# Weight preparation for the last gate matrix, split out as a generator and interleaved with the previous slice's seven block products

A Trainium2 kernel in Tile, reviewed for correctness before it was run.

## The reference

~~~python
import jax, jax.numpy as jnp
from jax import lax
import numpy as np
D_MODEL = 1024
BATCH = 1
SEQ = 1024
DEPTH = 1
DEC_BATCH = 8
DEC_SEQ = 8
PAST_LEN = 512
PAGE_SIZE = 128
HEAD_DIM = 64
RW_DIM = D_MODEL // 4
RW_HEADS = RW_DIM // HEAD_DIM
W_LORA = 64
A_LORA = 64
G_LORA = 128
RW_PROJ = 3 * RW_DIM + W_LORA + A_LORA + G_LORA
CONV_DIM = D_MODEL // 4
CONV_GROUPS = CONV_DIM // HEAD_DIM
CONV_K = 3
SB_DIM = D_MODEL // 2
SB_HEADS = SB_DIM // HEAD_DIM
SB_BIAS_INIT = -8.0
MIX_DIM = RW_DIM + CONV_DIM + SB_DIM
IN_COLS = RW_PROJ + 3 * CONV_DIM + 3 * SB_DIM
D_FF = 4 * D_MODEL
PLE_DIM = 256
Q_BLOCK = 128
RMS_EPS = 1e-6
GN_EPS = 64e-5
kernel_name = 'hybrid_rwkv7_shortconv_stickbreak_step'
def rmsnorm(x, g):
    xf = x.astype(jnp.float32)
    y = xf * lax.rsqrt(jnp.mean(xf * xf, axis=-1, keepdims=True) + RMS_EPS)
    return (y * g).astype(x.dtype)
def wkv7_scan(r, decay, k, v, a_vec, b_vec, s0):
    def step(s, inp):
        r_t, w_t, k_t, v_t, a_t, b_t = inp
        sa = jnp.einsum('bhvk,bhk->bhv', s, a_t)
        s = (s * w_t[:, :, None, :] + sa[..., None] * b_t[:, :, None, :]
             + v_t[..., None] * k_t[:, :, None, :])
        y = jnp.einsum('bhvk,bhk->bhv', s, r_t)
        return s, y
    xs = tuple(jnp.moveaxis(t, 1, 0) for t in (r, decay, k, v, a_vec, b_vec))
    s_final, ys = lax.scan(step, s0, xs)
    return jnp.moveaxis(ys, 0, 1), s_final
def rwkv7_mixer(proj, prev_row, s0, lw):
    B, T, _ = proj.shape
    f32 = jnp.float32
    proj = proj.astype(f32)
    prev = jnp.concatenate([prev_row.astype(f32)[:, None], proj[:, :-1]], axis=1)
    xs = proj + (prev - proj) * lw['mu_shift']
    cuts = [RW_DIM, 2 * RW_DIM, 3 * RW_DIM, 3 * RW_DIM + W_LORA, 3 * RW_DIM + W_LORA + A_LORA]
    r, k, v, dw, da, dg = jnp.split(xs, cuts, axis=-1)
    w_log = -jax.nn.softplus(-(lw['w0'] + jnp.tanh(dw) @ lw['w2'])) - 0.5
    decay = jnp.exp(-jnp.exp(w_log))
    a = jax.nn.sigmoid(lw['a0'] + da @ lw['a2'])
    g = jax.nn.sigmoid(dg) @ lw['g2']
    hs = lambda t: t.reshape(B, T, RW_HEADS, HEAD_DIM)
    kk = hs(k * lw['k_k'])
    kk = kk * lax.rsqrt(jnp.sum(kk * kk, axis=-1, keepdims=True) + 1e-12)
    k = k * (1.0 + (a - 1.0) * lw['k_a'])
    rh, kh, vh, ah = hs(r), hs(k), hs(v), hs(a)
    y, s_fin = wkv7_scan(rh, hs(decay), kh, vh, -kk, kk * ah, s0.astype(f32))
    mu = jnp.mean(y, axis=-1, keepdims=True)
    var = jnp.mean(jnp.square(y - mu), axis=-1, keepdims=True)
    yn = ((y - mu) * lax.rsqrt(var + GN_EPS)).reshape(B, T, RW_DIM) * lw['gn_w'] + lw['gn_b']
    bonus = jnp.sum(rh * kh * lw['r_k'], axis=-1, keepdims=True) * vh
    out = (yn + bonus.reshape(B, T, RW_DIM)) * g
    return out, s_fin, proj[:, -1]
def short_conv_mixer(pb, pc, px, conv_prev, conv_w):
    T = px.shape[1]
    u = pc * px
    ext = jnp.concatenate([conv_prev.astype(u.dtype), u], axis=1)
    y = conv_w[0] * ext[:, 0:T]
    for j in range(1, CONV_K):
        y = y + conv_w[j] * ext[:, j:j + T]
    return pb * y, ext[:, -(CONV_K - 1):]
def stick_breaking(q, k, v, past_len, bias):
    B, T, H, d = q.shape
    S = k.shape[1]
    qb = Q_BLOCK if T % Q_BLOCK == 0 else T
    nb = T // qb
    scale = d ** -0.5
    kf = k.astype(jnp.float32)
    vf = v.astype(jnp.float32)
    bias_f = bias.astype(jnp.float32)[None, :, None, None]
    k_pos = jnp.arange(S)
    q_blocks = jnp.moveaxis(q.reshape(B, nb, qb, H, d), 1, 0)
    q_pos_blocks = (past_len + jnp.arange(T)).reshape(nb, qb)
    def block(args):
        q_blk, q_pos = args
        z = jnp.einsum('bqhd,bkhd->bhqk', q_blk.astype(jnp.float32), kf) * scale + bias_f
        mask = k_pos[None, :] < q_pos[:, None]
        log_beta = jnp.where(mask, jax.nn.log_sigmoid(z), -jnp.inf)
        log_keep = jnp.where(mask, jax.nn.log_sigmoid(-z), 0.0)
        later = lax.cumsum(log_keep, axis=3, reverse=True) - log_keep
        wts = jnp.exp(log_beta + later)
        return jnp.einsum('bhqk,bkhd->bqhd', wts, vf)
    out = lax.map(block, (q_blocks, q_pos_blocks))
    return jnp.moveaxis(out, 0, 1).reshape(B, T, H, d).astype(q.dtype)
def decoder_layer(x, p, past_len, shift_prev, wkv_prev, conv_prev, k_past, v_past, lw):
    B, T, _ = x.shape
    h = rmsnorm(x, lw['g_mix'])
    proj = h @ lw['w_in']
    p_rw, p_cv, p_sb = jnp.split(proj, [RW_PROJ, RW_PROJ + 3 * CONV_DIM], axis=-1)
    o_rw, wkv_new, shift_new = rwkv7_mixer(p_rw, shift_prev, wkv_prev, lw)
    cb, cc, cx = jnp.split(p_cv, 3, axis=-1)
    o_cv, conv_new = short_conv_mixer(cb, cc, cx, conv_prev, lw['conv_w'])
    q, k, v = [t.reshape(B, T, SB_HEADS, HEAD_DIM) for t in jnp.split(p_sb, 3, axis=-1)]
    q = rmsnorm(q, lw['q_gain'])
    k = rmsnorm(k, lw['k_gain'])
    if k_past is None:
        k_all, v_all = k, v
    else:
        k_all = jnp.concatenate([k_past.astype(k.dtype), k], axis=1)
        v_all = jnp.concatenate([v_past.astype(v.dtype), v], axis=1)
    o_sb = stick_breaking(q, k_all, v_all, past_len, lw['sb_bias']).reshape(B, T, SB_DIM)
    mixed = jnp.concatenate([o_rw.astype(x.dtype), o_cv.astype(x.dtype), o_sb.astype(x.dtype)], axis=-1)
    x = x + mixed @ lw['w_out']
    h2 = rmsnorm(x, lw['g_mlp'])
    x = x + jnp.square(jax.nn.relu(h2 @ lw['w_up'])) @ lw['w_down']
    gate = jax.nn.sigmoid(rmsnorm(x, lw['g_ple']) @ lw['w_ple_gate'])
    x = x + gate * (p @ lw['w_ple_proj'])
    return (x, k, v, wkv_new.astype(wkv_prev.dtype), shift_new.astype(shift_prev.dtype),
            conv_new.astype(conv_prev.dtype))
def gather_past(cache_l, page_table):
    pages = cache_l[page_table]
    b, n, ps, hh, d = pages.shape
    return pages.reshape(b, n * ps, hh, d)
def run_trunk(x, p, past_len, shift, wkv, conv, cache_k, cache_v, page_table, params):
    ks, vs, wkvs, shifts, convs = [], [], [], [], []
    for l in range(DEPTH):
        lw = {name: arr[l] for name, arr in params.items()}
        if cache_k is None:
            k_past, v_past = None, None
        else:
            k_past = gather_past(cache_k[l], page_table)
            v_past = gather_past(cache_v[l], page_table)
        x, k_new, v_new, wkv_new, shift_new, conv_new = decoder_layer(
            x, p[l], past_len, shift[l], wkv[l], conv[l], k_past, v_past, lw)
        ks.append(k_new)
        vs.append(v_new)
        wkvs.append(wkv_new)
        shifts.append(shift_new)
        convs.append(conv_new)
    return (x, jnp.stack(ks), jnp.stack(vs), jnp.stack(wkvs), jnp.stack(shifts), jnp.stack(convs))
def setup_inputs(seed: int = 0) -> dict:
    key = jax.random.key(seed)
    keys = iter(jax.random.split(key, 48))
    f32 = jnp.float32
    def nrm(shape, scale=1.0):
        return jax.random.normal(next(keys), shape, f32) * scale
    n_pages = PAST_LEN // PAGE_SIZE
    n_phys = (DEC_BATCH * n_pages * 5) // 4
    page_table = jax.random.permutation(next(keys), n_phys)[:DEC_BATCH * n_pages]
    page_table = page_table.reshape(DEC_BATCH, n_pages).astype(jnp.int32)
    return {
        'x_prompt': nrm((BATCH, SEQ, D_MODEL)),
        'x_sample': nrm((DEC_BATCH, DEC_SEQ, D_MODEL)),
        'cache_k': nrm((DEPTH, n_phys, PAGE_SIZE, SB_HEADS, HEAD_DIM)),
        'cache_v': nrm((DEPTH, n_phys, PAGE_SIZE, SB_HEADS, HEAD_DIM)),
        'state_wkv': nrm((DEPTH, DEC_BATCH, RW_HEADS, HEAD_DIM, HEAD_DIM), 0.5),
        'state_shift': nrm((DEPTH, DEC_BATCH, RW_PROJ)),
        'state_conv': nrm((DEPTH, DEC_BATCH, CONV_K - 1, CONV_DIM)),
        'page_table': page_table,
        'p_prompt': nrm((DEPTH, BATCH, SEQ, PLE_DIM)),
        'p_sample': nrm((DEPTH, DEC_BATCH, DEC_SEQ, PLE_DIM)),
        'g_mix': 1.0 + nrm((DEPTH, D_MODEL), 0.1),
        'w_in': nrm((DEPTH, D_MODEL, IN_COLS), D_MODEL ** -0.5),
        'mu_shift': jax.random.uniform(next(keys), (DEPTH, RW_PROJ), f32, 0.0, 1.0),
        'w0': nrm((DEPTH, RW_DIM), 0.5) - 1.0,
        'w2': nrm((DEPTH, W_LORA, RW_DIM), 0.5 * W_LORA ** -0.5),
        'a0': nrm((DEPTH, RW_DIM), 0.5),
        'a2': nrm((DEPTH, A_LORA, RW_DIM), A_LORA ** -0.5),
        'g2': nrm((DEPTH, G_LORA, RW_DIM), G_LORA ** -0.5),
        'k_k': 1.0 + nrm((DEPTH, RW_DIM), 0.1),
        'k_a': 1.0 + nrm((DEPTH, RW_DIM), 0.1),
        'r_k': nrm((DEPTH, RW_HEADS, HEAD_DIM), 0.1),
        'gn_w': 1.0 + nrm((DEPTH, RW_DIM), 0.1),
        'gn_b': nrm((DEPTH, RW_DIM), 0.01),
        'conv_w': nrm((DEPTH, CONV_K, CONV_DIM), CONV_K ** -0.5),
        'q_gain': 1.0 + nrm((DEPTH, HEAD_DIM), 0.1),
        'k_gain': 1.0 + nrm((DEPTH, HEAD_DIM), 0.1),
        'sb_bias': SB_BIAS_INIT + nrm((DEPTH, SB_HEADS), 0.1),
        'w_out': nrm((DEPTH, MIX_DIM, D_MODEL), MIX_DIM ** -0.5),
        'g_mlp': 1.0 + nrm((DEPTH, D_MODEL), 0.1),
        'w_up': nrm((DEPTH, D_MODEL, D_FF), D_MODEL ** -0.5),
        'w_down': nrm((DEPTH, D_FF, D_MODEL), D_FF ** -0.5),
        'g_ple': 1.0 + nrm((DEPTH, D_MODEL), 0.1),
        'w_ple_gate': nrm((DEPTH, D_MODEL, D_MODEL), D_MODEL ** -0.5),
        'w_ple_proj': nrm((DEPTH, PLE_DIM, D_MODEL), PLE_DIM ** -0.5),
    }
def reference(x_prompt, x_sample, cache_k, cache_v, state_wkv, state_shift, state_conv, page_table,
              p_prompt, p_sample, g_mix, w_in, mu_shift, w0, w2, a0, a2, g2, k_k, k_a, r_k,
              gn_w, gn_b, conv_w, q_gain, k_gain, sb_bias, w_out, g_mlp, w_up, w_down, g_ple,
              w_ple_gate, w_ple_proj):
    params = dict(g_mix=g_mix, w_in=w_in, mu_shift=mu_shift, w0=w0, w2=w2, a0=a0, a2=a2, g2=g2,
                  k_k=k_k, k_a=k_a, r_k=r_k, gn_w=gn_w, gn_b=gn_b, conv_w=conv_w,
                  q_gain=q_gain, k_gain=k_gain, sb_bias=sb_bias, w_out=w_out, g_mlp=g_mlp,
                  w_up=w_up, w_down=w_down, g_ple=g_ple, w_ple_gate=w_ple_gate,
                  w_ple_proj=w_ple_proj)
    dt = x_prompt.dtype
    shift0 = jnp.zeros((DEPTH, BATCH, RW_PROJ), dt)
    wkv0 = jnp.zeros((DEPTH, BATCH, RW_HEADS, HEAD_DIM, HEAD_DIM), dt)
    conv0 = jnp.zeros((DEPTH, BATCH, CONV_K - 1, CONV_DIM), dt)
    (y_prompt, k_prompt, v_prompt, wkv_prompt, shift_prompt, conv_prompt) = run_trunk(
        x_prompt, p_prompt, 0, shift0, wkv0, conv0, None, None, None, params)
    (y_sample, k_sample, v_sample, wkv_sample, shift_sample, conv_sample) = run_trunk(
        x_sample, p_sample, PAST_LEN, state_shift, state_wkv, state_conv,
        cache_k, cache_v, page_table, params)
    return (y_prompt, y_sample, k_prompt, v_prompt, wkv_prompt, shift_prompt, conv_prompt,
            k_sample, v_sample, wkv_sample, shift_sample, conv_sample)
_drawn_inputs = setup_inputs
def setup_inputs(seed=0):
    import zlib
    import numpy as np
    out = dict(_drawn_inputs(seed))
    spreads = {}
    factors = {'cache_k': 6.051,
     'cache_v': 4.938,
     'gn_b': 23.275,
     'q_gain': 8.0,
     'sb_bias': 8.0,
     'g_ple': 4.864}
    for name, (base, spread) in spreads.items():
        noise = np.random.default_rng([zlib.crc32(name.encode()), seed]).standard_normal(out[name].shape)
        drawn = base * np.exp(spread * noise) if base else spread * noise
        out[name] = __import__('jax').numpy.asarray(drawn.astype(out[name].dtype))
    for name, factor in factors.items():
        out[name] = (out[name] * factor).astype(out[name].dtype)
    return out
~~~

## The kernel before

This version passed the check below.

Parts that the change does not touch are left out, as marked.

~~~python
import itertools
import math
from contextlib import ExitStack
import concourse.bass as bass
import concourse.tile as tile
from concourse import mybir
from concourse._compat import with_exitstack
from concourse.masks import make_identity
import concourse._compat as _compat
def _warn_once_fixed(msg, *args, **kwargs):
    kwargs.pop("level", None)
_compat.warn_once_per_call_stack = _warn_once_fixed
_compat.log.warn_once_per_call_stack = _warn_once_fixed
bass.log.warn_once_per_call_stack = _warn_once_fixed
F32 = mybir.dt.float32
F32R = mybir.dt.float32r
I32 = mybir.dt.int32
AF = mybir.ActivationFunctionType
ALU = mybir.AluOpType
AX = mybir.AxisListType
PSUM = bass.MemoryType.PSUM
DRAM = bass.MemoryType.DRAM
D = 1024
NP = 1024
NB = 8
NJ = 8
NS = NB * NJ
T = NP + NS
CH = ((0, 384), (384, 384), (768, 320))
C0 = math.exp(-0.5)
RMS_EPS = 1e-6
GN_EPS = 64e-5
PAGES = 4
NA = 15
AA = 2
CA = (5, 4)
AB_ = 2
@with_exitstack
def hybrid_step(ctx: ExitStack, tc: tile.TileContext, I, O):
    nc = tc.nc
    V, S, G, PE, SP = nc.vector, nc.scalar, nc.gpsimd, nc.tensor, nc.sync
# ... lines 42 to 48 left out
    consts = ctx.enter_context(tc.tile_pool(name="consts", bufs=1))
    dram = ctx.enter_context(tc.tile_pool(name="dram", bufs=1, space=DRAM))
    psum = ctx.enter_context(tc.tile_pool(name="psum", bufs=1, space=PSUM))
    def banks(*ids):
        turn = itertools.cycle(ids)
        def take():
            i = next(turn)
            return psum.tile([128, 512], F32, name=f"b{i}", bufs=1)
# ... lines 57 to 63 left out
    def bigs(pool, name):
        return [pool.tile([128, 4, T], F32R, name=f"{name}{g}", tag="big", bufs=4) for g in range(2)]
    ar_s = dram.tile([3, 2, 128, T], F32, name="ar_s")
    bk_s = dram.tile([2, 2, 128, T], F32, name="bk_s")
    bon_s = dram.tile([2, 128, T], F32, name="bon_s")
    g_s = dram.tile([2, 128, T], F32, name="g_s")
    stk_s = dram.tile([2, 8, 2, 64, NP], F32, name="stk_s")
    v_s = dram.tile([8, 8, 128, 128], F32, name="v_s")
    new_s = [dram.tile([NS, 512], F32, name=f"new{n}") for n in range(3)]
    l_s = dram.tile([16, 4, 64, 64], F32, name="l_s"), dram.tile([1, 4, 64, 64], F32, name="l_s1")
    t_s = dram.tile([2, 16, 4, 2, 32, 32], F32, name="t_s"), dram.tile([4, 1, 4, 2, 16, 16], F32, name="t_s1")
    mix_s = dram.tile([8, 128, T], F32, name="mix_s")
    xp_in = I["x_prompt"][0]
    xs_in = I["x_sample"].rearrange("b j d -> (b j) d")
    hpool = tc.alloc_tile_pool(name="hT", bufs=1)
    hT = bigs(hpool, "h_hi"), bigs(hpool, "h_lo")
    wpool = tc.alloc_tile_pool(name="w_in", bufs=1, reuse_waits="tile")
    rp = tc.alloc_tile_pool(name="rw", bufs=1, reuse_waits="tile")
    km = tc.alloc_tile_pool(name="wkv_masks", bufs=1, side="right", reuse_waits="tile")
    xpool = tc.alloc_tile_pool(name="x", bufs=1, side="right", reuse_waits="tile")
    def x_tile(i):
        r = 128 if i < 8 else NS
        xt = xpool.tile([128, D], F32, name="xt", bufs=4)
# ... lines 87 to 89 left out
    gbc = xpool.tile([128, D], F32, name="gbc")
# ... lines 91 to 93 left out
    ident = consts.tile([128, 128], F32)
    make_identity(nc, ident)
    ident_r = consts.tile([128, 128], F32R)
    G.tensor_copy(ident_r, ident)
    bones = consts.tile([128, 128], F32)
# ... lines 99 to 101 left out
    onesq = consts.tile([128, 128], F32)
    G.memset(onesq, 1.0)
    eps_rms = consts.tile([128, 1], F32)
    G.memset(eps_rms, RMS_EPS)
    eps_kk = consts.tile([128, 1], F32)
    G.memset(eps_kk, 1e-12)
    eps_gn = consts.tile([128, 1], F32)
# ... lines 109 to 111 left out
    pcs = consts.tile([128, 2, 24], F32)
    class Weights:
        def __init__(self, pool):
            self.pool = pool
        def load(self, src, nk=8, ncol=256, tag="w", sub=None):
            wh = self.pool.tile([128, nk * ncol], F32R, name="wh", tag=tag + "h", bufs=2)
            wl = self.pool.tile([128, nk * ncol], F32R, name="wl", tag=tag + "l", bufs=2)
            wh3, wl3 = (w[:, :nk * ncol].rearrange("p (k c) -> p k c", k=nk) for w in (wh, wl))
            step = max(1, 1024 // ncol)
            for k0 in range(0, nk, step):
                n = min(step, nk - k0)
                raw = self.pool.tile([128, 1024], F32, name="wr", bufs=2)
# ... lines 124 to 139 left out
    W = Weights(wpool)
# ... lines 141 to 143 left out
    for i in range(9):
# ... lines 145 to 149 left out
        st = xpool.tile([128, 2], F32, name="st", bufs=5)
        h = xpool.tile([128, D], F32, name="h", bufs=3)
        S.activation(h[:r], xt[:r], AF.Square, accum_out=st[:r, 0:1])
        S.activation(st[:r, 1:2], st[:r, 0:1], AF.Sqrt, bias=eps_rms[:r], scale=1.0 / D)
        rs = xpool.tile([128, 1], F32, name="rs", bufs=5)
# ... lines 155 to 168 left out
    prow = consts.tile([nrows, 128], F32)
# ... lines 170 to 176 left out
    par = consts.tile([128, nrows], F32)
# ... lines 178 to 180 left out
    om = consts.tile([128, 10], F32)
    V.tensor_scalar(om[:, 0:8], par[:, col["mu_shift"]:col["mu_shift"] + 8], -1.0, 1.0, op0=ALU.mult, op1=ALU.add)
    V.tensor_scalar(om[:, 8:10], par[:, col["k_a"]:col["k_a"] + 2], -1.0, 1.0, op0=ALU.mult, op1=ALU.add)
    mfull = km.tile([128, 2, 2, 64], F32, name="mfull")
# ... lines 185 to 198 left out
    lvl = km.tile([128, 64], F32, name="lvl")
# ... lines 200 to 202 left out
    id128 = km.tile([128, 64], F32, name="id128")
    for s in range(2):
        G.tensor_copy(id128[64 * s:64 * s + 64, :], ident[64 * s:64 * s + 64, 64 * s:64 * s + 64])
    bp = tc.alloc_tile_pool(name="wkv_base", bufs=1, side="right", reuse_waits="tile")
    def wkv_products(j, am, bm):
        for c0 in (0, 8, 16):
# ... lines 209 to 215 left out
            LT = bp.tile([128, 8, 64], F32, name="LT", bufs=2)
# ... lines 217 to 221 left out
    def wkv_base(pool, nc_, BS, l_s, t_s, tags=("Z", "X", "Q"), bufs=(1, 1, 1)):
        na = 64 // BS
        np_ = nc_ * 4
        P_ = slice(0, na * np_)
        Z = pool.tile([128, BS, BS], F32, name="base_Z", tag=tags[0], bufs=bufs[0])
        X = pool.tile([128, 2, BS, BS], F32, name="base_X", tag=tags[1], bufs=bufs[1])
        Q = pool.tile([128, BS * BS // 4], F32, name="base_Q", tag=tags[2], bufs=bufs[2])
# ... lines 229 to 242 left out
    LW = NP + 2 + NB * (NJ + 2)
    def pe_tile(name, dtype=F32):
        return rp.tile([128, LW], dtype, name=name, tag="pe", bufs=12)
# ... lines 246 to 253 left out
    shT = rp.tile([128, 8, NB], F32, name="shT")
# ... lines 255 to 260 left out
    reset = rp.tile([128, T], F32, name="reset")
# ... lines 262 to 264 left out
    last = rp.tile([9, 1024], F32, name="last")
    def rw_tile(w, m, ct):
# ... lines 267 to 271 left out
        for t0, n in CH:
# ... lines 273 to 281 left out
            if np_ < n:
                x3 = xs[:, NP:T].rearrange("p (b j) -> p b j", j=NJ)
                V.scalar_tensor_tensor(x3, rs3[:, :, 0:8], P1("mu_shift", ct), x3, op0=ALU.mult, op1=ALU.add)
        pt = tr()
        PE.transpose(pt[:9, :128], raw[:, NP:NP + 81:9], ident)
# ... lines 287 to 318 left out
    for j in range(2):
        t_ = slice(0, T)
        kx = rw_tile(W.load(w_in[:, 256 + 128 * j:384 + 128 * j], ncol=128), 0, 2 + j)
        kn = pe_tile("kn")
        S.activation(kn[:, t_], kx[:, t_], AF.Square, scale=P1("k_k", j))
# ... lines 324 to 327 left out
        rk = rp.tile([128, 9, 2], F32, name="rk", bufs=2)
# ... lines 329 to 331 left out
        for a in range(2):
            rb = pe_tile("rb", F32R)
            rbs.append((rb, rp.tile([128, 2, 64], F32R, name=f"rb8{a}")))
# ... lines 335 to 351 left out
        cum = pe_tile("cum")
        V.tensor_tensor_scan(cum[:, t_], reset, sg[j][:, t_], 0.0, op0=ALU.mult, op1=ALU.add)
        pm = sg[j]
        G.tensor_sub(pm[:, t_], cum[:, t_], pm[:, t_])
# ... lines 356 to 364 left out
        if j:
            wkv_base(bp, 16, 32, l_s[0], t_s[0])
        V.tensor_scalar(aa[j][:, t_], aa[j][:, t_], P1("k_a", j), om[:, 8 + j:9 + j], op0=ALU.mult, op1=ALU.add)
        with tc.issue_after(last_l.ins):
            V.tensor_mul(kx[:, t_], kx[:, t_], aa[j][:, t_])
# ... lines 370 to 373 left out
        G.tensor_copy(pcs[:, j, 16:24], cum[:, NP + NJ - 1:T:NJ])
        rx = rw_tile(W.load(w_in[:, 128 * j:128 * j + 128], ncol=128), 0, j)
        V.tensor_mul(cum[:, t_], rx[:, t_], cum[:, t_])
        SP.dma_start(ar_s[0, j], cum[:, t_])
        V.scalar_tensor_tensor(rx[:, t_], rx[:, t_], P1("r_k", j), kx[:, t_], op0=ALU.mult, op1=ALU.mult)
        vx = rw_tile(W.load(w_in[:, 512 + 128 * j:640 + 128 * j], ncol=128), 0, 4 + j)
        SP.dma_start(ar_s[2, j], vx[:, t_])
        for t0, n in CH:
# ... lines 382 to 388 left out
    sbp = tc.alloc_tile_pool(name="sb", bufs=1, reuse_waits="tile")
# ... lines 390 to 395 left out
    def wkv_local(cs, res, local, sample=False):
        ne = len(cs)
        E = range(ne)
        P_ = slice(0, 64 * ne)
# ... lines 400 to 403 left out
        ar = kp.tile([128, ne, 2, 3, 64], F32, name="ar", bufs=1 if sample else 3)
        bk = kp.tile([128, ne, 2, 2, 64], F32, name="bk", bufs=1 if sample else 3)
        TT = kp.tile([128, 4, 2, 64], F32, name="TT", bufs=1 if sample else 3)
# ... lines 407 to 416 left out
        BS = 16 if sample else 32
# ... lines 418 to 423 left out
        AB = kp.tile([128, ne, 4, 192], F32, name="AB", bufs=1 if sample else 3)
        mk = mfull[:, 1 if sample else 0].rearrange("p a t -> p (a t)")[:, None, None, :].to_broadcast([128, ne, 2, 128])
        for both in ((0,), (1,)) if sample else ((0, 1),):
# ... lines 427 to 434 left out
            for s in both:
                V.tensor_mul(AB[:, 0:ne, s:4:2, 64:192], p4s[s][:, 0:ne], mk)
        yield
        pn = local()
        for e in E:
# ... lines 440 to 443 left out
        UV = kp.tile([128, ne, 4, 64], F32, name="UV", bufs=1 if sample else 3)
# ... lines 445 to 450 left out
        S.copy(UV[:, 0:ne], pn[:, 0:256 * ne].rearrange("p (e h c) -> p e h c", e=ne, h=4))
        yield
        px = local()
        for h in range(4):
            for e in E:
                PE.matmul(h4(px)[es(e), h, :], AB[ks(e), e, h, 128:192], UV[ks(e), e, h, :], start=True, stop=True)
        X = kp.tile([128, 4, 64], F32, name="X", bufs=1 if sample else 2)
        S.copy(X[P_], h4(px)[P_])
        if not sample:
            LM = kp.tile([128, 4, 64], F32, name="LM", bufs=1 if sample else 2)
            for e in E:
                V.tensor_mul(LM[es(e)], AB[es(e), e, :, 128:192], lvl[es(e), None, :].to_broadcast([64, 4, 64]))
            yield
            py = local()
            for h in range(4):
                for e in E:
                    PE.matmul(h4(py)[es(e), h, :], LM[es(e), h, :], TT[es(e), h, 1, :], start=True, stop=True)
            Y1 = kp.tile([128, 4, 64], F32, name="Y1", bufs=1 if sample else 2)
            S.copy(Y1, h4(py))
            yield
            pd = local()
            for h in range(4):
                for e in E:
                    PE.matmul(h4(pd)[es(e), h, :], Y1[es(e), h, :], TT[es(e), h, 0, :], start=True, stop=True)
            V.tensor_add(TT[:, :, 0], h4(pd), TT[:, :, 0])
            yield
        else:
            yield
        psv = local()
        p4 = h4(psv, 512)
# ... lines 481 to 487 left out
        Wm = kp.tile([128, 4, 64], F32, name="Wm", bufs=1 if sample else 2)
        V.tensor_copy(Wm[P_], p4[P_, :, 64:128])
        yield
        Rm = kp.tile([128, ne, 2, 64], F32, name="Rm", bufs=1 if sample else 3)
        FT = kp.tile([128, ne, 2, 64], F32, name="FT", bufs=1 if sample else 3)
# ... lines 493 to 503 left out
    def wkv_out(c0, n, Yg, chain):
        N = 2 * n
        t_ = slice(c0, c0 + n)
        gt = kp.tile([128, 2, n], F32, name="gt", bufs=1)
        SP.dma_start(gt[:, :, :n], g_s[:, :, t_].rearrange("j p t -> p j t"))
        bt = kp.tile([128, 2, n], F32, name="bt", bufs=1)
# ... lines 510 to 512 left out
        yc = kp.tile([128, 2, n], F32, name="yc", bufs=2)
        yv = yc[:, :, :n]
        V.scalar_tensor_tensor(yv, j2(pm, N), -1.0 / 64, Yg, op0=ALU.mult, op1=ALU.add)
        yield
        sq = kp.tile([128, 2, n], F32, name="sqy", bufs=1)
        sv = sq[:, :, :n]
# ... lines 519 to 521 left out
        S.activation(sv, j2(pv, N), AF.Sqrt, bias=eps_gn, scale=1.0 / 64)
        yield
        V.reciprocal(sv, sv)
        V.tensor_mul(yv, yv, sv)
        for j in range(2):
            V.tensor_scalar(yv[:, j], yv[:, j], P1("gn_w", j), P1("gn_b", j), op0=ALU.mult, op1=ALU.add)
        G.tensor_add(yv, yv, bt[:, :, :n])
        G.tensor_mul(yv, yv, gt[:, :, :n])
        SP.dma_start(mix_s[0:2, :, t_].rearrange("j p t -> p j t"), yv)
    state = [None]
    def wkv_chain(c, AB, UV, Wm, Rm, FT):
# ... lines 533 to 539 left out
        PG = kp.tile([128, 2, 2, 64], F32, name="PG", bufs=2)
        V.tensor_mul(PG, g4, pcs[:, :, c:c + 2].rearrange("p j e -> p e j")[:, :, :, None].to_broadcast([128, 2, 2, 64]))
        yield
        for e in range(2):
            St = state[0]
# ... lines 545 to 556 left out
            Sn = kp.tile([128, 2, 64], F32, name="St", bufs=3)
            for j in range(2):
                V.scalar_tensor_tensor(Sn[:, j, :], j2(pf)[:, j, :], pcs[:, j, c + e:c + e + 1], PG[:, e, j, :],
                                       op0=ALU.mult, op1=ALU.add)
            state[0] = Sn
            yield
        Yg = kp.tile([128, 2, 128], F32, name="Yg", bufs=2)
        S.copy(Yg.rearrange("p j (e t) -> p e j t", e=2), p4)
        yield
        yield from wkv_out(c * 64, 128, Yg, chain)
    def run(*gens):
        gens = list(gens)
        while gens:
            for g in list(gens):
                if next(g, gens) is gens:
                    gens.remove(g)
    def wkv_prompt_chunks():
        ready = {}
        def locals_(pairs, bank, wait):
            for _ in range(wait):
                yield
            for c in pairs:
                res = []
                yield from wkv_local((c, c + 1), res, bank)
                ready[c] = res
        def chains():
            for c in range(0, 16, 2):
                while c not in ready:
                    yield
                yield from wkv_chain(c, *ready.pop(c))
        steps = chains()
        both = banks(3, 4)
        run(locals_(range(0, 16, 4), both, 0), locals_(range(2, 16, 4), both, 5), steps, steps)
        St = state[0]
# ... lines 591 to 593 left out
        ot = kp.tile([128, 2, 64], F32, name="St", bufs=3)
# ... lines 595 to 597 left out
    def wkv_sample_chunk(bank):
        sp = kp
        wkv_base(kp, 1, 16, l_s[1], t_s[1], ("um", "GS", "um"), (2, 1, 2))
        bm = sp.tile([128, NB, 64], F32, name="bm")
# ... lines 602 to 609 left out
        S0 = sp.tile([128, 2, NB, 64], F32, name="S0")
        for j in range(2):
            pt = bank()
            s_in = sp.tile([128, NB, 64], F32, name="s_in", tag="um", bufs=2)
            for s in range(2):
# ... lines 615 to 620 left out
        res = []
        run(wkv_local((16,), res, bank, True))
        AB, UV, Wm, Rm, _ = res
        Yg = kp.tile([128, 2, 64], F32, name="Yg")
        py = bank()
        for j in range(2):
            for h in (2 * j, 2 * j + 1):
# ... lines 628 to 633 left out
        S.copy(Yg, j2(py))
        run(wkv_out(NP, 64, Yg, bank))
        for j in range(2):
            pg, pf = bank(), bank()
            ums = []
            for h in (2 * j, 2 * j + 1):
                um = sp.tile([128, NB, 64], F32, name="um", tag="um", bufs=2)
# ... lines 641 to 644 left out
            for h in (2 * j, 2 * j + 1):
                bmk = sp.tile([64, NB, 64], F32, name="bmk", bufs=1)
                V.tensor_mul(bmk, AB[0:64, 0, h, None, 0:64].to_broadcast([64, NB, 64]), bm[0:64])
                PE.matmul(pf[hp(h), :], Wm[0:64, h, :], bmk.rearrange("p b k -> p (b k)"), start=True, stop=True)
            FT = sp.tile([128, NB, 64], F32, name="FTs", tag="um", bufs=2)
            V.tensor_add(FT, pf.rearrange("p (b k) -> p b k", b=NB), id128[:, None, :].to_broadcast([128, NB, 64]))
            GS = sp.tile([128, NB, 64], F32, name="GS", bufs=1)
            S.copy(GS.rearrange("p b k -> p (b k)"), pg)
            pn = bank()
            for b in range(NB):
                for s in range(2):
# ... lines 656 to 658 left out
            V.tensor_mul(GS, GS, pcs[:, j, 16:24, None].to_broadcast([128, NB, 64]))
            po = bank()
            for b in range(NB):
                for s in range(2):
                    hs = slice(64 * s, 64 * s + 64)
                    PE.matmul(po[hs, b * 64:b * 64 + 64], GS[hs, b, :], ident[hs, hs], start=True, stop=True)
            so = sp.tile([128, NB, 64], F32, name="so", tag="um", bufs=2)
# ... lines 666 to 669 left out
    kp = tc.alloc_tile_pool(name="wkv", bufs=1, side="right", reuse_waits="tile")
    wkv_prompt_chunks()
    kp.release()
    kp = tc.alloc_tile_pool(name="wkv_s", bufs=1, side="right", reuse_waits="tile")
    ap = tc.alloc_tile_pool(name="att_a", bufs=1, side="right", reuse_waits="tile")
    SB0 = 1792
    gains = sbp.tile([128, 2, 64], F32, name="gains")
    gainT = sbp.tile([128, 2], F32, name="gainT")
# ... lines 678 to 686 left out
    def project(hf, n, w, i0):
# ... lines 688 to 697 left out
        nat = sbp.tile([128, 2, 256], F32, name="nat", bufs=5)
# ... lines 699 to 702 left out
        if n < 2:
            sq = sbp.tile([128, 512], F32, name="sq", bufs=1)
            S.square(sq[:, :256 * ni], ps)
            ss = sbp.tile([128, 8], F32, name="ss", bufs=3)
# ... lines 707 to 711 left out
    def keep(hf, n, i0, nat):
# ... lines 713 to 715 left out
        if n == 1 or n == 0 and i0 == 8:
            out = sbp.tile([128, 2, 256], F32, name="kg", bufs=2)
# ... lines 718 to 727 left out
        if n == 2 and i0 < 8:
            for i in range(2):
                src = nat[:, i].rearrange("p (h d) -> p h d", h=4)
                spl = sbp.tile([128, 4, 128], F32R, name="spl", tag="st", bufs=4)
# ... lines 732 to 734 left out
    def stack(hf, n, i0, nat):
# ... lines 736 to 742 left out
        hl = [sbp.tile([128, 512], F32R, name=f"st{e}", tag="st", bufs=4) for e in "hl"]
# ... lines 744 to 751 left out
    for hf in range(2):
        for n in range(3):
            w = W.load(w_in[:, SB0 + 512 * n + 256 * hf:SB0 + 512 * n + 256 * hf + 256])
            for i0 in range(0, 9, 2):
                nat, last = project(hf, n, w, i0)
# ... lines 757 to 765 left out
    def attention(ap, q0, q1, zbank, wbank, obank, AHEAD):
        bias = ap.tile([128, 2, 8], F32, name="bias")
# ... lines 768 to 771 left out
        def prep(h):
            stk = []
            for name, n, r0 in (("k", 1, 0), ("q", 0, 256 * q0), ("x", 0, 256 * q0)):
                r = slice(r0, 256 * q1)
                o = ap.tile([128, 256 * q1 - r0], F32R, name=f"stk_{name}", bufs=2)
# ... lines 777 to 782 left out
            vs = ap.tile([128, 2 * q1, 128], F32R, name="vs", bufs=2)
# ... lines 784 to 786 left out
        def weights(h, qb):
            kk, qa, qx, _ = heads[h]
            for i in (2 * qb, 2 * qb + 1):
                L = 128 * (i + 1)
                q = slice(i * 128 - 256 * q0, i * 128 + 128 - 256 * q0)
                beta = ap.tile([128, 256 * q1], F32, name="beta", bufs=2 * AHEAD + 2)
                keep = ap.tile([128, 256 * q1 + 1], F32, name="keep", bufs=3 if q0 else 2)
# ... lines 794 to 809 left out
        def values(h, qb):
# ... lines 811 to 815 left out
            for g in range(qb + 1):
                pw = wbank()
                wh = ap.tile([128, 2, 256], F32R, name="wth", bufs=2)
                wl = ap.tile([128, 2, 256], F32R, name="wtl", bufs=2)
# ... lines 820 to 836 left out
            o32 = ap.tile([128, 256], F32, name="o32", bufs=2)
# ... lines 838 to 842 left out
        for n in range(len(units) + AHEAD):
# ... lines 844 to 847 left out
            if n >= AHEAD:
                values(*units[n - AHEAD])
            yield
    cv = tc.alloc_tile_pool(name="cv", bufs=1, reuse_waits="tile")
    gemm_cv = banks(0, 1)
    def convolution():
        cst = cv.tile([16, 256], F32, name="cst")
        SP.dma_start(cst, I["state_conv"][0].rearrange("b i c -> (b i) c"))
        CV0 = 1024
        cc, ue, yu = [], [], []
        w = W.load(w_in[:, CV0 + 256:CV0 + 512])
        for j in range(2):
            t = cv.tile([128, LW], F32, name="cc", bufs=2)
            cc.append(t)
            for t0, n in CH:
                ps = gemm_cv()
                gemm_t(ps, w, j, hT, t0, n)
                S.copy(t[:, t0:t0 + n], ps[:, :n])
                yield
        w = W.load(w_in[:, CV0 + 512:CV0 + 768])
        for j in range(2):
            u = cv.tile([128, LW], F32, name="ue", bufs=2)
# ... lines 870 to 875 left out
            for t0, n in CH:
# ... lines 877 to 880 left out
                if np_ < n:
                    V.tensor_mul(us3[:, :, 2:], ps[:, np_:n].rearrange("p (b j) -> p b j", j=NJ),
                                 cc[j][:, NP:T].rearrange("p (b j) -> p b j", j=NJ))
                yield
            pt = gemm_cv()
            for i in range(2):
                PE.transpose(pt[:9, i * 128:i * 128 + 128], u[:, NP + i:NP + i + 81:10], ident)
            cl = cv.tile([9, 2, 128], F32, name="cl", bufs=2)
# ... lines 889 to 893 left out
            V.scalar_tensor_tensor(y[:, 0:LW - 2], u[:, 1:LW - 1], P1("conv_w", 2 + j), y[:, 0:LW - 2],
                                   op0=ALU.mult, op1=ALU.add)
            V.scalar_tensor_tensor(y[:, 0:LW - 2], u[:, 0:LW - 2], P1("conv_w", j), y[:, 0:LW - 2],
                                   op0=ALU.mult, op1=ALU.add)
        w = W.load(w_in[:, CV0:CV0 + 256])
        for j in range(2):
            y = cc[j]
            for t0, n in CH:
# ... lines 902 to 905 left out
                if np_ < n:
                    y3 = ue[j][:, 0:NS].rearrange("p (b j) -> p b j", j=NJ)
                    V.tensor_mul(y3, ps[:, np_:n].rearrange("p (b j) -> p b j", j=NJ),
                                 y[:, NP + 2:NP + 2 + NB * 10].rearrange("p (b j) -> p b j", j=10)[:, :, 0:NJ])
                yield
            SP.dma_start(mix_s[2 + j][:, 0:NP], y[:, 0:NP])
            SP.dma_start(mix_s[2 + j][:, NP:T], ue[j][:, 0:NS])
    wkv_sample_chunk(banks(2))
    conv, att = convolution(), attention(ap, 0, 2, banks(3, 4), banks(5, 6), banks(7), AA)
    run(*[conv] * CA[0], *[att] * CA[1])
    cv.release()
    wpool.release()
    hpool.release()
    wpool = tc.alloc_tile_pool(name="w_mlp", bufs=1, reuse_waits="tile")
    xpa = tc.alloc_tile_pool(name="x_a", bufs=1, reuse_waits="tile")
    hpa = tc.alloc_tile_pool(name="h_a", bufs=1, reuse_waits="tile")
    wka = tc.alloc_tile_pool(name="work_a", bufs=1, reuse_waits="tile")
# ... lines 923 to 931 left out
    def raw_weights(src, k0, kp, c0, nc_):
        raw = wpool.tile([128, 1024], F32, name="wr", bufs=2)
# ... lines 934 to 936 left out
    def split_piece(src, sub=None, pool=None, tag="w", bufs=10):
        hl = [(pool or wpool).tile([128, 512], F32R, name=f"{tag}{e}", bufs=bufs) for e in "hl"]
# ... lines 939 to 941 left out
        return hl
    def load(src, nk, ncol, sub=None):
        w = Pieces(nk)
        kp, cp = w.kp, w.cp
        for c0 in range(0, ncol, 2 * cp):
            n = min(2 * cp, ncol - c0)
            for k0 in range(0, nk, kp):
                r3 = raw_weights(src, k0, kp, c0, n)
                for c in range(0, n, cp):
                    w.hl[k0 // kp, (c0 + c) // cp] = split_piece(r3[:, :, c:c + cp], sub)
        return w
    def gemm_p(ps, w, m, x, t0, n, nk=8):
# ... lines 954 to 959 left out
    W_ = PAGES * 128 + NS
# ... lines 961 to 963 left out
    def page_rows(pool):
        idx = pool.tile([128, 32], I32, name="idx")
        pti = pool.tile([128, 32], I32, name="pti")
        src = I["page_table"]
        SP.dma_start(pti, bass.AP(tensor=src.tensor, offset=src.offset, ap=[[0, 128], [1, 32]]))
        io = pool.tile([128, 32], I32, name="io")
# ... lines 970 to 972 left out
        def page(pool, name, rows_, b, n, bufs):
            t = pool.tile([128, 512], F32, name=name, bufs=bufs)
# ... lines 975 to 979 left out
    def row_constants(pool):
        qi = pool.tile([128, 1], I32, name="qi")
        G.iota(qi, pattern=[[0, 1]], base=0, channel_multiplier=1)
        def bits(mask, scale):
            i = pool.tile([128, 1], I32, name="qm_i", bufs=2)
            V.tensor_scalar(i, qi, mask, None, op0=ALU.bitwise_and)
            t = pool.tile([128, 1], F32, name=f"bits{mask}")
# ... lines 987 to 992 left out
        hi = pool.tile([128, 1], F32, name="hi")
        V.tensor_add(hi, lo, qm)
        V.tensor_add(head, head, pair)
        kj = pool.tile([128, 4, 8], F32, name="kj")
        G.iota(kj, pattern=[[32, 4], [1, 8]], base=0, channel_multiplier=0, allow_small_or_imprecise_dtypes=True)
        ej = pool.tile([128, 16], F32, name="ej")
        G.iota(ej, pattern=[[1, 16]], base=0, channel_multiplier=0, allow_small_or_imprecise_dtypes=True)
        before = pool.tile([128, 2, 16], F32, name="before")
# ... lines 1001 to 1003 left out
        neg = pool.tile([128, 4, NS], F32, name="neg")
        G.memset(neg, -1.0e30)
        for bp in range(4):
            V.tensor_scalar(neg[:, bp, 16 * bp:16 * bp + 16], before[:, 0], 1.0e30, -1.0e30, op0=ALU.mult, op1=ALU.add)
        own = pool.tile([128, 4], F32, name="own")
        V.tensor_scalar(own, ej[:, 0:4], pick, None, op0=ALU.is_equal)
        same = pool.tile([128, 32], F32, name="same")
        V.tensor_scalar(same, kj.rearrange("p r q -> p (r q)"), rq, None, op0=ALU.is_equal)
        db = pool.tile([128, 2], F32, name="db")
        biases = pool.tile([128, 2, 8], F32, name="biases")
# ... lines 1014 to 1020 left out
    def decode():
        nat = []
        for n in range(3):
            t = dp.tile([64, 4, 128], F32, name=f"d{n}")
# ... lines 1025 to 1027 left out
        Qb = dp.tile([128, 4, NB, 32], F32, name="Qb")
        G.memset(Qb, 0.0)
        kT = dp.tile([128, 4, NS], F32, name="kT")
# ... lines 1031 to 1050 left out
        o32 = dp.tile([128, 4, NS], F32, name="do32")
        for bp in range(4):
            kts = []
            for s in range(2):
                b = 2 * bp + s
                KT = dp.tile([128, 4, 512], F32, name="KT", bufs=3)
# ... lines 1057 to 1065 left out
            beta = dp.tile([128, W_], F32, name="dbeta", bufs=2)
            keep = dp.tile([128, W_ + 1], F32, name="dkeep", bufs=2)
# ... lines 1068 to 1074 left out
            wT = dp.tile([128, 5, 128], F32, name="wT", bufs=2)
# ... lines 1076 to 1082 left out
            po = pdc()
            behind = fetched[0].ins
            for e in range(2):
                for n in range(PAGES + 1):
                    if n < PAGES:
                        with tc.issue_after(behind):
                            vp = page(dp, "vpg", vrows, 2 * bp + e, n, 4)
                    else:
# ... lines 1091 to 1095 left out
            ow = dp.tile([128, 4, 64], F32, name="ow", bufs=2)
# ... lines 1097 to 1104 left out
    class Part:
        def __init__(self, xpool, pool, hpool, t0, n, chunks):
            self.pool, self.hpool, self.t0, self.n, self.chunks = pool, hpool, t0, n, chunks
            self.x = xpool.tile([128, 8, n], F32, name="x")
            self.ntmp, self.nbig = 4, n
            self.tiles = range(t0 // 128, -(-(t0 + n) // 128))
        def big(self, name):
            return [[self.hpool.tile([128, 4, self.nbig], F32R, name=f"{name}{e}{g}", tag="big", bufs=4)[:, :, :self.n]
                     for g in range(2)] for e in "hl"]
        def act(self, name, dtype):
            return self.pool.tile([128, 2, self.n], dtype, name=name, tag="act", bufs=4)
        def tmp(self, name):
            return self.pool.tile([128, 512], F32, name=name, tag="tmp", bufs=self.ntmp)
        def load_mix(self, ms):
# ... lines 1119 to 1121 left out
            for m in ms:
# ... lines 1123 to 1126 left out
                V.tensor_sub(lo, t, f(hi))
        def load_x(self, bank):
            t0 = self.t0
            for i in self.tiles:
                r = 128 if i < 8 else NS
                for g in range(2):
                    xt = self.tmp("xr")
                    c = slice(g * 512, g * 512 + 512)
                    SP.dma_start(xt[:r], xp_in[i * 128:i * 128 + 128, c] if i < 8 else xs_in[:, c])
                    pt = bank().rearrange("p (k t) -> p k t", k=4)
                    for k in range(4):
                        PE.transpose(pt[:, k, :r], xt[:r, k * 128:k * 128 + 128], ident[:r, :r])
                    S.copy(self.x[:, 4 * g:4 * g + 4, i * 128 - t0:i * 128 - t0 + r], pt[:, :, :r])
        def norm(self, gain, bank, wide=False, pool=False):
            self.h = self.big("n")
            for m in range(8):
# ... lines 1143 to 1150 left out
                V.scalar_tensor_tensor(lo, self.x[:, m], P1(gain, m), f(hi), op0=ALU.mult, op1=ALU.subtract)
            self.rms(bank, wide)
        def rms(self, bank, wide=False):
            sums, sq = self.act("sums", F32), [self.act("sq", F32) for _ in range(2)]
# ... lines 1155 to 1160 left out
            self.rb = self.pool.tile([128, self.n], F32, name="rb", bufs=1)
            if not wide:
                n, ni = self.n, len(self.tiles)
                ps = bank()
                for i in range(ni):
                    e = min(n, 128 * i + 128)
                    PE.matmul(ps[:, i:i + 1], sums[:, 0, e - 128:e], onesq[:, 0:1], start=True, stop=True)
                rs = self.pool.tile([128, ni], F32, name="rs", bufs=2)
                S.activation(rs, ps[:, :ni], AF.Sqrt, bias=eps_rms, scale=1.0 / D)
                V.reciprocal(rs, rs)
                for t0 in range(0, n, 512):
                    r = min(512, n - t0)
                    ps = bank()
                    for i in range(t0 // 128, -(-(t0 + r) // 128)):
                        c = min(128, n - 128 * i)
# ... lines 1176 to 1178 left out
            else:
                for t0, n in self.chunks:
                    ps = bank()
                    PE.matmul(ps[:, :n], onesq, sums[:, 0, t0:t0 + n], start=True, stop=True)
                    S.activation(self.rb[:, t0:t0 + n], ps[:, :n], AF.Sqrt, bias=eps_rms, scale=1.0 / D)
                    V.reciprocal(self.rb[:, t0:t0 + n], self.rb[:, t0:t0 + n])
        def operands(self, gain, ids, pool, bufs, direct=False):
            n = self.n // 2
            out = {}
            for i in ids:
                t = pool.tile([128, 4, 2 * n], F32R, name=f"op{i}", tag="big", bufs=bufs)
# ... lines 1190 to 1218 left out
    w_up, w_down = I["w_up"][0], I["w_down"][0]
    def out_proj(p, k0=0, nk=8, bank=acc, order=None):
        nm = 16 // nk
        x = [h[k0 // 4:] for h in p.h]
        for m0 in order or range(0, 8, nm):
            w = load(w_out[k0 * 128:(k0 + nk) * 128, m0 * 128:(m0 + nm) * 128], nk, nm * 128)
            for m in range(m0, m0 + nm):
                for t0, n in p.chunks:
                    ps = bank()
                    gemm_p(ps, w, m - m0, x, t0, n, nk=nk)
                    V.tensor_add(p.x[:, m, t0:t0 + n], ps[:, :n], p.x[:, m, t0:t0 + n])
    def up(p, fb):
        w = load(w_up[:, fb * 256:fb * 256 + 256], 8, 256)
        ah, al = p.act("ah", F32R), p.act("al", F32R)
        for m in range(2):
# ... lines 1234 to 1249 left out
        V.tensor_sub(s_[2], a[0, 0], a[1, 0])
        V.tensor_sub(s_[3], a[0, 1], s_[1])
        return {2: s_[1], 3: s_[2], 1: s_[0], 11: a[0, 0], 12: a[0, 1], 4: s_[3], 22: a[1, 1]}
    def seven(w, ops, n, bank, held, add, out):
        def product(i, j):
            o = bank()[:, :n]
            wh, wl = (t.rearrange("p (k c) -> p k c", k=4) for t in w[i])
            x = ops[j]
            for k in range(4):
                PE.matmul(o, wh[:, k], x[:, 0, k], start=k == 0, stop=False)
                PE.matmul(o, wh[:, k], x[:, 1, k], start=False, stop=False)
                PE.matmul(o, wl[:, k], x[:, 0, k], start=False, stop=k == 3)
            return o
        q6, q7, q5 = product(2, 2), product(3, 3), product(1, 1)
        p1 = held("p1")
        S.copy(p1, product(11, 11))
        u2 = add("u2", q6, p1)
        u3 = add("u3", q7, u2)
        v = add("v", q5, u2)
        out(1, 1, add("c", q5, u3))
        out(0, 0, add("c", product(12, 21), p1))
        out(0, 1, add("c", product(4, 22), v))
        out(1, 0, add("c", product(22, 4), u3))
    def up7(p, fb, ops, pool):
        t = block_sums(w_up, fb * 256, [pool.tile([128, 512], F32, name=f"s{i}") for i in range(4)])
        w = {i: split_piece(t[i], pool=pool, tag="ws", bufs=4) if i < 11 else split_piece(t[i]) for i in t}
        n = p.n // 2
        ah, al = p.act("ah", F32R), p.act("al", F32R)
# ... lines 1278 to 1283 left out
        def held(name):
            return pool.tile([128, n], F32, name=name)
        def add(name, c, t):
            r = p.tmp("c")[:, :n] if name == "c" else held(name)
            V.tensor_add(r, c, t)
            return r
        seven(w, ops, n, up_bank, held, add, out)
        last_up[:] = ends
        return p, fb, ah, al
    def down(p, fb, ah, al, bank=acc, sub=V):
        w = load(w_down[fb * 256:fb * 256 + 256, :], 2, 1024, sub=sub)
        for m in range(8):
            for t0, n in p.chunks:
                ps = bank()
                gemm_p(ps, w, m, ([ah], [al]), t0, n, nk=2)
                V.tensor_add(p.x[:, m, t0:t0 + n], ps[:, :n], p.x[:, m, t0:t0 + n])
    w_out = I["w_out"][0]
    A = Part(xpa, wka, hpa, 0, 512, ((0, 512),))
# ... lines 1302 to 1308 left out
    pre = tc.alloc_tile_pool(name="pages", bufs=1, side="right", reuse_waits="tile")
# ... lines 1310 to 1312 left out
    ap = tc.alloc_tile_pool(name="att_b", bufs=1, side="right", reuse_waits="tile")
    run(attention(ap, 2, 4, banks(3, 4), banks(5, 6), banks(7), AB_))
    ap.release()
    dp = tc.alloc_tile_pool(name="dec", bufs=1, side="right", reuse_waits="tile")
# ... lines 1317 to 1319 left out
    mpb = tc.alloc_tile_pool(name="mlp_b", bufs=1, side="right", reuse_waits="tile")
    B = Part(mpb, mpb, mpb, 512, 576, ((0, 288), (288, 288)))
# ... lines 1322 to 1331 left out
    down(*before)
    B.rms(banks(6, 7))
    ops = B.operands("g_mlp", (2, 3, 1, 4), mpb, 4)
    before, u = u, up(A, NA)
    down(*before, sub=G)
# ... lines 1337 to 1339 left out
    hpb = tc.alloc_tile_pool(name="h_b", bufs=1, reuse_waits="tile")
    ops.update(B.operands("g_mlp", (11, 21, 22), hpb, 3))
    up_bank, down_bank = banks(0, 1, 2, 3, 4), banks(5, 6, 7)
    u = up7(B, 0, ops, hpb)
    for fb in range(1, 16):
        u, before = up7(B, fb, ops, hpb), u
        down(*before, bank=down_bank)
    hpb.release()
    A.pool = A.hpool = wka = tc.alloc_tile_pool(name="ple_a", bufs=1, reuse_waits="tile")
    A.ntmp, A.nbig = 2, B.n
    pp_in, ps_in = I["p_prompt"][0, 0], I["p_sample"][0].rearrange("b j d -> (b j) d")
    wg_, wp_ = I["w_ple_gate"][0], I["w_ple_proj"][0]
    yp = y_prompt[0]
    ys = y_sample.rearrange("b j d -> (b j) d")
    def ple_inputs(p):
        p.p = [[p.act(f"p{e}", F32R)] for e in "hl"]
        for i in p.tiles:
# ... lines 1357 to 1365 left out
            V.tensor_sub(p.p[1][0][:, :, dst], p3, f(p.p[0][0][:, :, dst]))
    def gated(p, w2_, m2, m, t0, n, gate):
        pp = pproj()
        gemm_p(pp, w2_, m2, p.p, t0, n, nk=2)
        g = p.tmp("g")[:, :n]
        V.tensor_mul(g, gate, p.rb[:, t0:t0 + n])
# ... lines 1372 to 1374 left out
    def store(p, m):
# ... lines 1376 to 1382 left out
        if p is B:
# ... lines 1384 to 1387 left out
            SP.dma_start(ys[:, c], yt[:NS, :128])
    def gate(p, sl):
        w = load(wg_[:, sl * 256:sl * 256 + 256], 8, 256)
        w2_ = load(wp_[:, sl * 256:sl * 256 + 256], 2, 256)
        for m2 in range(2):
            for t0, n in p.chunks:
                ps = acc()
                gemm_p(ps, w, m2, p.h, t0, n)
                gated(p, w2_, m2, 2 * sl + m2, t0, n, ps[:, :n])
            store(p, 2 * sl + m2)
    def gate7(p, sl, ops):
        n = p.n // 2
        s_ = [A.act("s", F32) for _ in range(2)]
        t = block_sums(wg_, sl * 256, [s_[i // 2][:, i % 2] for i in range(4)])
        w = {i: split_piece(t[i]) for i in t}
        w2_ = load(wp_[:, sl * 256:sl * 256 + 256], 2, 256)
        u = [A.act("u", F32) for _ in range(2)]
        names = ("p1", "u2", "u3", "v")
        def held(name):
            i = names.index(name)
            return u[i // 2][:, i % 2, :n]
        def add(name, c, t):
            r = p.tmp("c")[:, :n] if name == "c" else held(name)
            V.tensor_add(r, c, t)
            return r
        def out(m2, e, c):
            gated(p, w2_, m2, 2 * sl + m2, e * n, n, c)
            if (m2, e) == (0, 1):
                store(p, 2 * sl)
        seven(w, ops, n, banks(0, 1, 2, 7), held, add, out)
        store(p, 2 * sl + 1)
    down(*u, bank=down_bank)
    with tc.issue_after(last_up[0].ins), tc.issue_after(last_up[1].ins):
        A.norm("g_ple", banks(0, 1), pool=True)
    ple_inputs(A)
    gate(A, 0)
    ops = B.operands("g_ple", (2, 3, 1, 4), mpb, 4)
    B.rms(banks(3, 4))
    gate(A, 1)
    ple_inputs(B)
    gate(A, 2)
    gate(A, 3)
    ops.update(B.operands("g_ple", (11, 21, 22), wka, 4, direct=True))
    for sl in range(4):
        gate7(B, sl, ops)
    mpb.release()
    wka.release()
    xpa.release()
    wpool.release()
_INS = ["x_prompt", "x_sample", "cache_k", "cache_v", "state_wkv", "state_shift", "state_conv", "page_table",
# ... lines 1438 to 1440 left out
_OUTS = [(1, 1024, 1024), (8, 8, 1024), (1, 1, 1024, 8, 64), (1, 1, 1024, 8, 64), (1, 1, 4, 64, 64), (1, 1, 1024),
         (1, 1, 2, 256), (1, 8, 8, 8, 64), (1, 8, 8, 8, 64), (1, 8, 4, 64, 64), (1, 8, 1024), (1, 8, 2, 256)]
def kernel(**inputs):
# ... lines 1444 to 1448 left out
    for name in _INS:
        a = np.ascontiguousarray(inputs[name])
        arrays[f"in_{name}"] = a
        ins[name] = nc.dram_tensor(f"in_{name}", a.shape, mybir.dt.from_np(a.dtype), kind="ExternalInput").ap()
    outs = [nc.dram_tensor(f"out_{i}", s, F32, kind="ExternalOutput").ap() for i, s in enumerate(_OUTS)]
# ... lines 1454 to 1458 left out
~~~

## The change

The final PLE gate for the second token part runs as four slices of a seven-product block scheme, and each slice used to prepare its own weights just before its products. The change moves that preparation into `gate7_weights`, a generator that forms the block sums, splits the seven operands into high and low parts, loads the slice's piece of `w_ple_proj`, and yields after each operand. `seven` advances the generator once per product, so the next slice's weights arrive behind the current slice's matmuls. Slice 0 is prepared up front, and a fresh dictionary is handed from slice to slice.

~~~diff
--- before.py
+++ after.py
@@ -1249,17 +1249,19 @@
         V.tensor_sub(s_[1], s_[0], a[0, 0])
         V.tensor_sub(s_[2], a[0, 0], a[1, 0])
         V.tensor_sub(s_[3], a[0, 1], s_[1])
         return {2: s_[1], 3: s_[2], 1: s_[0], 11: a[0, 0], 12: a[0, 1], 4: s_[3], 22: a[1, 1]}
-    def seven(w, ops, n, bank, held, add, out):
+    def seven(w, ops, n, bank, held, add, out, behind=()):
+        behind = iter(behind)
         def product(i, j):
             o = bank()[:, :n]
             wh, wl = (t.rearrange("p (k c) -> p k c", k=4) for t in w[i])
             x = ops[j]
             for k in range(4):
                 PE.matmul(o, wh[:, k], x[:, 0, k], start=k == 0, stop=False)
                 PE.matmul(o, wh[:, k], x[:, 1, k], start=False, stop=False)
                 PE.matmul(o, wl[:, k], x[:, 0, k], start=False, stop=k == 3)
+            next(behind, None)
             return o
         q6, q7, q5 = product(2, 2), product(3, 3), product(1, 1)
         p1 = held("p1")
         S.copy(p1, product(11, 11))
@@ -1394,14 +1396,18 @@
                 ps = acc()
                 gemm_p(ps, w, m2, p.h, t0, n)
                 gated(p, w2_, m2, 2 * sl + m2, t0, n, ps[:, :n])
             store(p, 2 * sl + m2)
-    def gate7(p, sl, ops):
-        n = p.n // 2
+    def gate7_weights(sl, w):
         s_ = [A.act("s", F32) for _ in range(2)]
         t = block_sums(wg_, sl * 256, [s_[i // 2][:, i % 2] for i in range(4)])
-        w = {i: split_piece(t[i]) for i in t}
-        w2_ = load(wp_[:, sl * 256:sl * 256 + 256], 2, 256)
+        for i in t:
+            w[i] = split_piece(t[i])
+            if i == 2:
+                w["p"] = load(wp_[:, sl * 256:sl * 256 + 256], 2, 256)
+            yield
+    def gate7(p, sl, ops, w, behind):
+        n = p.n // 2
         u = [A.act("u", F32) for _ in range(2)]
         names = ("p1", "u2", "u3", "v")
         def held(name):
             i = names.index(name)
@@ -1410,12 +1416,12 @@
             r = p.tmp("c")[:, :n] if name == "c" else held(name)
             V.tensor_add(r, c, t)
             return r
         def out(m2, e, c):
-            gated(p, w2_, m2, 2 * sl + m2, e * n, n, c)
+            gated(p, w["p"], m2, 2 * sl + m2, e * n, n, c)
             if (m2, e) == (0, 1):
                 store(p, 2 * sl)
-        seven(w, ops, n, banks(0, 1, 2, 7), held, add, out)
+        seven(w, ops, n, banks(0, 1, 2, 7), held, add, out, behind)
         store(p, 2 * sl + 1)
     down(*u, bank=down_bank)
     with tc.issue_after(last_up[0].ins), tc.issue_after(last_up[1].ins):
         A.norm("g_ple", banks(0, 1), pool=True)
@@ -1427,10 +1433,15 @@
     ple_inputs(B)
     gate(A, 2)
     gate(A, 3)
     ops.update(B.operands("g_ple", (11, 21, 22), wka, 4, direct=True))
+    w = {}
+    for _ in gate7_weights(0, w):
+        pass
     for sl in range(4):
-        gate7(B, sl, ops)
+        after = {}
+        gate7(B, sl, ops, w, gate7_weights(sl + 1, after) if sl < 3 else ())
+        w = after
     mpb.release()
     wka.release()
     xpa.release()
     wpool.release()
~~~

## The check

The check is the build for the chip, then a run in the instruction-level simulator with its race detector on. The run must end, and the outputs must be finite and agree with the reference within bounds. The ways it can end:

A. it passes
B. a data race: two accesses to the same memory (SBUF, PSUM or DRAM) that nothing orders, a PSUM bank conflict among them
C. a semaphore race: a wait that different increments can meet, or an increment or clear that is not ordered with a wait and can change what the wait sees
D. deadlock or hang: instructions wait on each other for ever, whether the build finds the cycle, the simulator stops, or the run times out
E. NaN or inf turns up in an output or on the way
F. wrong values: finite, but they differ from the reference by more than the check allows
G. a read of memory that was never written or still holds another tile's data, or an access out of bounds
H. the build refuses the kernel: no space, an operand or instruction that the hardware rules do not allow, or a check of the builder such as low-precision accumulation
I. the chip stops the program with an error

## The review, before the run

**Trip counts.** `gate7_weights` yields once per key of `t`, which is seven times. `seven` makes seven products and calls `next(behind, None)` after each. All seven pieces and `w["p"]` therefore exist when `w = after` runs. The last slice and `up7` pass an empty iterable, so their path is unchanged. Safe.

**Keys and numerics.** `"p"` cannot collide with the integer keys, and `out` reads `w["p"]` from its own slice. The products and their order are unchanged. Safe.

**`act` ring (tag "act", 4 slots in `wka`).** The first-write order becomes s0 (2 tiles), s1 (2), u0 (2), s2 (2), u1 (2).
- s0 and s1 can use slots freed by earlier work, including A's `p` pair.
- u0 takes s0's slots once slice 0 is split.
- s2 needs s1 or u0 back. Neither of those waits on s2.

No cycle here.

**Split pieces (`wh`/`wl`, `bufs=10`).** A slice needs seven pieces plus what appears to be one piece for `wp_` (2 × 256 = 512 columns), eight in all.
- The next slice's first two pieces take the two spare slots.
- The other six need six of this slice's pieces released. Pieces 2, 3, 1, 11, 12 and 4 are all consumed by products of this slice.
- Under strict rotation, the fourth piece of the next slice would wait for the old `wp` piece. That piece is freed by the last `gated`, which does not depend on the next slice's pieces.

This can cost overlap, but it does not close a cycle.

**PSUM.** `banks(0, 1, 2, 7)` and `pproj` are untouched, and weight preparation uses no bank. Tile supplies the semaphores. Nothing new for B or C.

**Raw staging (`wr`, `bufs=2`).** This is the place that deserves the least trust. `raw_weights` allocates `wpool.tile([128, 1024], F32, name="wr", bufs=2)`. `block_sums` covers a 1024 × 256 slab, which is 2048 floats per partition and so two raw tiles. Its head is not shown, but no other staging tile is passed in.

It returns views of those tiles: `11: a[0, 0], 12: a[0, 1], ... 22: a[1, 1]`. The first raw tile stays live until operands 11 and 12 are split, and the second until 22 is split. Both `wr` slots are then occupied.

The old code split all seven operands and only then called `load(wp_...)`, so the third raw tile found a freed slot. The new code calls it inside the loop at `if i == 2:`, after only the first split. Code order is now:

1. raw0 and raw1 are loaded and the sums formed.
2. Operand 2 is split into `wh`/`wl`.
3. raw2 is allocated for `wp_` and its piece is split into `wh`/`wl`.
4. Operands 3, 1, 11, 12, 4 and 22 are split into `wh`/`wl`.

The waits are as follows:
- The DMA into raw2 needs raw0 or raw1 released.
- raw0 needs the splits of 11 and 12. raw1 needs the split of 22.
- Those splits first write `wh`/`wl` tiles that come after the `wp_` piece in the same tags, and tiles of one tag are first written in code order.
- The `wp_` piece cannot be written before raw2 holds data.

So raw2 waits for split 11/12, which waits for the `wp_` piece, which waits for raw2. Ten `wh` slots do not help, because it is the order within the tag that blocks. Reordering other ready work does not help either, since every link is a slot, tag-order or data dependence.

It bites in the prelude `for _ in gate7_weights(0, w): pass`, before any overlap starts. Loading `wp_` before `block_sums`, or after operand 22 as before, would avoid it. The build's slot scheduler should report it.

**Residual doubt.** The start of `block_sums` is hidden. If its operands were staged outside `wr`, the cycle would vanish and the rest looks sound.

Chances: A 13%, B 2%, C 1%, D 78%, E 0.5%, F 2%, G 1.5%, H 1.5%, I 0.5%.

Forecast: D.

## The result

The version deadlocked.

~~~text
DeadlockException: Deadlock detected!
Tile wr_18860 (needed by I-18861, InstDMACopy from kernel.py::935) is waiting for a slot of tag 'wr' (without tag= or offset=, a tile's tag is its name) of pool 'w_mlp' (bufs=2); all of that tag's slots are held by wr_18848, wr_18850.
If the tiles on a line above must be live at the same time, raise bufs= for their tag or give some of them another tag.
  line 1465, in kernel: with tile.TileContext(nc, schedule_with_timeline_sim=True) as tc:
~~~

## The repair

A later version passed the same check. Against the failing version:

~~~diff
--- before.py
+++ after.py
@@ -1396,19 +1396,19 @@
                 ps = acc()
                 gemm_p(ps, w, m2, p.h, t0, n)
                 gated(p, w2_, m2, 2 * sl + m2, t0, n, ps[:, :n])
             store(p, 2 * sl + m2)
     def gate7_weights(sl, w):
         s_ = [A.act("s", F32) for _ in range(2)]
         t = block_sums(wg_, sl * 256, [s_[i // 2][:, i % 2] for i in range(4)])
         for i in t:
             w[i] = split_piece(t[i])
-            if i == 2:
+            if i == 22:
                 w["p"] = load(wp_[:, sl * 256:sl * 256 + 256], 2, 256)
             yield
     def gate7(p, sl, ops, w, behind):
         n = p.n // 2
         u = [A.act("u", F32) for _ in range(2)]
         names = ("p1", "u2", "u3", "v")
         def held(name):
             i = names.index(name)
             return u[i // 2][:, i % 2, :n]
~~~

## Why

**The fault.** `gate7_weights` calls `load` for `w_ple_proj` under `if i == 2:`, after the first of seven splits. At that point the splits of operands 11, 12 and 22 have still to read their raw tiles.

**Code order, one call of `gate7_weights`:**
1. `block_sums(wg_, sl * 256, ...)` covers 8 × 256 = 2048 floats per partition. A `wr` tile is `[128, 1024]`, so this takes two of them, raw0 and raw1. Its return line hands out views of these tiles: `11: a[0, 0], 12: a[0, 1]` and `22: a[1, 1]`.
2. `split_piece(t[2])` reads `s_[1]`, not a raw tile, and releases neither.
3. `load(wp_...)` allocates a third `wr` tile, raw2, and then splits it into a `wh`/`wl` pair.
4. `split_piece` runs for 3, 1, 11, 12, 4 and 22.

**Holders and waiter.** The holders, raw0 and raw1, come first in code. The waiter, raw2, comes after them. The last readers of the holders, the splits of 11, 12 and 22, come after the waiter.

**The cycle.** The tag `wr` has `bufs=2`, so raw2's DMA waits until raw0 or raw1 is released. Blocks 11, 12 and 22 lie in these two tiles, at least one in each whether the slab is cut by rows or by columns, so each tile needs at least one of those three splits. Those splits write `wh`/`wl` tiles of the default tag that come after the `wp_` piece, and tiles of one tag get their slots in code order. The `wp_` piece needs the data in raw2. So raw2 waits for a later split, that split waits for the `wp_` piece, and the `wp_` piece waits for raw2.

The message agrees: a tile of tag `wr`, `bufs=2`, needed by an `InstDMACopy`, with the slots held by two other `wr` tiles. The line it names, 935, falls in the left-out lines just after the `wr` allocation in `raw_weights`.

The version before the change split all seven operands in one comprehension and only then called `load`, so its third raw tile found a free slot.

**The repair.** One line changes: `if i == 2:` becomes `if i == 22:`. 22 is the last key of the dictionary, so `load` now follows every split. The `wp_` piece no longer stands ahead of the splits that free raw0 and raw1. This cures the cycle; no buffer is added and no check is relaxed.

The interleaving in code is kept. `seven` makes seven products, and the seventh `next(behind, None)` runs the split of 22 and the load. `w["p"]` therefore exists before `w = after`.

**Not involved.** The repair leaves `next(behind, None)`, the `behind` argument, the per-slice dictionary, `w["p"]` in `out`, the loop over `sl`, the PSUM banks, the "act" ring and the ten `wh`/`wl` slots as they were, and that version passes. Interleaving preparation with products is not the fault.

**Not settled.** The start of `block_sums` is left out, so that wr_18848 and wr_18850 are its two raw tiles is an inference from sizes and from the repair, and which of the two holds block 12 is not shown. The message names the slot wait but not the `wh`/`wl` leg. It does not say which call of `gate7_weights` made the tile. `load` placed before `block_sums` should also break the cycle; this was not run.

## On a chip

The build stopped with `DeadlockException`, so this version yields no program that could reach a chip. Hand-written waits of the same circular form would hang there: the Trainium skill, "Debugging Trainium Hangs", lists an unsatisfiable set of dependencies or semaphore waits among the causes of kernel hangs.

## The review in hindsight

The review was right in letter and mechanism. The deciding step was to ask how long the raw tiles live rather than how many pieces exist: "The first raw tile stays live until operands 11 and 12 are split, and the second until 22 is split. Both `wr` slots are then occupied."

It then compared where `load` stood before and after the change. It closed the loop through the order of the `wh`/`wl` tags, and noted that "Ten `wh` slots do not help, because it is the order within the tag that blocks." Without that leg, the splits could have run first and freed a slot.

Of its two proposed cures, the one "after operand 22 as before" is the repair that passed. Its doubt about the hidden start of `block_sums` was fair.

One statement goes further than the code shown: it puts operand 12 in the first raw tile, while the lines that cut the slab are left out; the cycle stands either way. The message does not name the call, but "It bites in the prelude" follows from the code: every call of `gate7_weights` has the same order, and the prelude's call is the first.

## What to carry to other kernels

When a load is moved earlier among the steps that consume an earlier load, count the staging slots still held at the new place and list the last reader of each. If no slot is free, and those last readers all come later in code and write a tag that the moved load's own output also uses, code order within that tag closes the cycle, however many slots the tag has. Views returned from a helper keep the staging tile alive until their last use. Moving the load behind the last reader cured it here, with no extra slot.
